# A change to a kernel

A Trainium2 kernel in raw Bass. Each change is traced through the code before it is run; then its result is given, and at the end why.

## The inputs

From the reference program:

~~~python
D_MODEL = 1024
BATCH = 1
SEQ = 512
DEPTH = 2
GRID_W = 64
NUM_MIXERS = 2
HEAD_DIM = 64
MIX_WIDTH = D_MODEL
A_HEADS = MIX_WIDTH // HEAD_DIM
A_WIN_ROWS = 8
A_WIN_COLS = 16
B_Q_HEADS = MIX_WIDTH // HEAD_DIM
B_KV_HEADS = 4
B_QBLK = 128
ROPE_THETA = 10000.0
ROPE_SECTION = HEAD_DIM // 2
PLE_DIM = 256
NORM_EPS = 1e-6
DEPTH_2 = 1
NSA_HEADS = 8
NSA_KV = 2
NSA_REP = NSA_HEADS // NSA_KV
RWKV_HEADS = 8
NSA_WIDTH = NSA_HEADS * HEAD_DIM
RWKV_WIDTH = RWKV_HEADS * HEAD_DIM
MIX_WIDTH_2 = NSA_WIDTH + RWKV_WIDTH
KV_WIDTH = NSA_KV * HEAD_DIM
ROPE_DIM = HEAD_DIM // 4
ROPE_THETA_2 = 500000.0
CMP_BLOCK = 32
CMP_STRIDE = 16
CMP_HIDDEN = 256
SEL_BLOCK = 64
SEL_TOPK = 8
WINDOW = 512
Q_BLOCK = 128
DECAY_RANK = 64
ICLR_RANK = 64
RWKV_SHIFT_WIDTH = 3 * RWKV_WIDTH + DECAY_RANK + ICLR_RANK
IN_SIZES = (NSA_WIDTH, KV_WIDTH, KV_WIDTH, KV_WIDTH, KV_WIDTH, KV_WIDTH, KV_WIDTH,
            3 * NSA_HEADS, NSA_WIDTH, RWKV_SHIFT_WIDTH, RWKV_WIDTH)
RMS_EPS = 1e-6
def setup_inputs(seed=0):
    out = dict(first_inputs(seed))
    for name, value in second_inputs(seed + 1).items():
        if name != "x":
            out[name + "_2"] = value
    return out
def setup_inputs(seed=0):
    import zlib
    import numpy as np
    out = dict(_drawn_inputs(seed))
    spreads = {}
    factors = {'norm_g': 5.456,
     'a_rpb': 6.865,
     'b_q_norm': 8.0,
     'b_k_norm': 8.0,
     'ple_norm_g': 12.869,
     'cmp_pos_k_2': 8.0,
     'cmp_w1_k_2': 3.064,
     'cmp_w2_k_2': 2.768,
     'cmp_pos_v_2': 5.071,
     'decay_up_2': 8.0,
     'k_k_2': 21.249,
     'gn_w_2': 2.815,
     'gn_b_2': 7.459}
    for name, (base, spread) in spreads.items():
        noise = np.random.default_rng([zlib.crc32(name.encode()), seed]).standard_normal(out[name].shape)
        drawn = base * np.exp(spread * noise) if base else spread * noise
        out[name] = __import__('jax').numpy.asarray(drawn.astype(out[name].dtype))
    for name, factor in factors.items():
        out[name] = (out[name] * factor).astype(out[name].dtype)
    return out
~~~

## The kernel

This version passes the check below. Parts that the changes do not touch are left out, as marked.

~~~python
import math
from contextlib import ExitStack
import numpy as np
import concourse.bass as bass
from concourse import mybir
F32 = mybir.dt.float32
F32R = mybir.dt.float32r
BF16 = mybir.dt.bfloat16
I32 = mybir.dt.int32
ALU = mybir.AluOpType
ACT = mybir.ActivationFunctionType
X = mybir.AxisListType.X
P = 128
D = 1024
T = 512
NT = T // P
KB = D // P
# ... lines 18 to 30 left out
    parts, at, n = [], {}, 0
# ... lines 32 to 34 left out
        at[name] = (n, a.shape[1])
# ... lines 36 to 75 left out
def program(nc, A, out):
    ctx = ExitStack()
    with ctx:
# ... lines 79 to 90 left out
        hT = sb2("hT", [P, KB, T], (0, KB * T))
# ... lines 92 to 95 left out
        stat = sb("stat", [P, 640])
# ... lines 97 to 102 left out
        bank = [ctx.enter_context(nc.psum_tensor(f"bank{b}", [P, 512], F32)) for b in range(NBANK)]
        x_kept = nc.dram_tensor("x_kept", [NT, P, D], F32, kind="Internal").ap()
        scratch = nc.dram_tensor("rpb_rows", [16, 1024], F32, kind="Internal").ap()
        def C(name):
            o, n = CAT[name]
            return cst[:, o:o + n]
        def ap(base, dims, off=0):
            return bass.AP(base.tensor, base.offset + off, [list(base.ap[0])] + [list(d) for d in dims])
# ... lines 111 to 113 left out
        ident = C("ident")
# ... lines 115 to 133 left out
        halves, HI, splits = [], {}, []
# ... lines 135 to 197 left out
        filled = sem("filled")
# ... lines 199 to 219 left out
        def S(name):
            if name not in made:
                made[name] = sem(name)
            return made[name]
        order, slot, J, who, nth, count = [], {}, {}, {}, {}, {"a": 0, "v": 0}
        def take(eng, key):
            eng.wait_ge(filled, J[key] + 1)
            return bank[slot[key]]
        given = {"a": 0, "v": 0}
        def give(ins, key):
            given[who[key]] += 1
            assert nth[key] == given[who[key]], (key, nth[key], given)
            ins.then_inc(drained[who[key]], 1)
        def evacuated(eng, key):
            eng.wait_ge(drained[who[key]], nth[key])
        qT = area(0, 4096).rearrange("p (j t) -> p j t", j=8)
        kT = area(4096, 4096).rearrange("p (j t) -> p j t", j=8)
        va = area(8192, 4096).rearrange("p (i n) -> p i n", i=NT)
# ... lines 238 to 240 left out
        ptA = area(16384, 4096).rearrange("p (b e h d) -> p b e h d", b=2, e=2, h=2)
        pA = area(21504, 4096).rearrange("p (b d) -> p b d", b=8)
        ext = area(25600, 1024).rearrange("p (b d) -> p b d", b=2)
        bias = [area(20480, 512), area(20992, 512), area(26624, 512), area(27136, 512)]
# ... lines 245 to 247 left out
        hTf = hT[:, :, :].rearrange("p k t -> p (k t)")
# ... lines 249 to 310 left out
        AR = hT[:, :, :].rearrange("p (j i) t -> p (j i t)", j=4).rearrange("p (j i a t) -> p j i a t", j=4, i=4, a=2)
# ... lines 312 to 325 left out
        mixB = hT[:, :, :].rearrange("p (j h) t -> p j h t", h=2)[:, :, 0, :]
        PC = stat[:, 544:576].rearrange("p (j c) -> p j c", j=4)
# ... lines 328 to 340 left out
        def _(pe):
            def begin(key, consumer, apart=False):
                n = len(order)
                if n >= NBANK:
                    evacuated(pe, order[n - NBANK])
                order.append(key)
                if not apart:
                    opened.append(key)
                slot[key], who[key] = n % NBANK, consumer
                return bank[slot[key]]
            opened = []
            def end(ins, key=None):
                key = key or opened.pop(0)
                J[key] = len(J)
                count[who[key]] += 1
                nth[key] = count[who[key]]
                ins.then_inc(filled, 1)
            def mm(o, l, r, start, stop):
                return nc.tensor.matmul(o, l, r, start=start, stop=stop)
            def need(name):
                n = HI[name]
                pe.wait_ge(raw_loaded[n % NRAW], 16 * (n // NRAW + 1))
            def turn_half(tag, i, hf, src):
                b = begin((tag, i, hf), "v")
                for q in range(4):
                    o = (4 * hf + q) * P
                    ins = nc.tensor.transpose(b[:, q * P:(q + 1) * P], src[:, o:o + P], ident)
# ... lines 368 to 372 left out
            def need3(name):
                pe.wait_ge(s_wlo, splits.index(HI[name]) + 1)
            def used3(name):
                half_last[HI[name]] = len(J) - 1
            def three(o, left, right, start, stop):
                mm(o, left[0], right[0], start, False)
                mm(o, left[0], right[1], False, False)
                return mm(o, left[1], right[0], False, stop)
# ... lines 381 to 416 left out
            def out_proj(tag, l):
# ... lines 418 to 420 left out
                for n in range(4):
# ... lines 422 to 430 left out
                    if n == 0:
                        pe.wait_ge(s_p[l], 16 * NT)
                        for k in range(2):
                            b = begin(("pT", l, k), "v")
                            for i in range(NT):
                                ins = nc.tensor.transpose(b[:, i * P:(i + 1) * P], p_tm[:, i, k * P:(k + 1) * P], ident)
# ... lines 437 to 461 left out
            end(nc.tensor.transpose(b[:, 0:P], vrow[:, :], ident))
# ... lines 463 to 482 left out
            def scoresA(j):
                for hf in range(2):
                    b = [begin(("AS", 4 * j + 2 * hf + e), "v") for e in range(2)]
                    last = [None, None]
                    for m in range(2):
                        t = 2 * hf + m
                        for e in range(2):
                            q, k = qT[64 * e:64 * e + 64, j, :], kT[64 * e:64 * e + 64, j, :]
                            l = q[:, P * t:P * t + P]
                            r = k[:, P * t:P * t + 256] if t < 3 else ap(k, [(384, 2), (1, P)])
                            last[e] = mm(b[e][:, m * 256:(m + 1) * 256], l, r, True, True)
                    for ins in last:
                        end(ins)
# ... lines 496 to 522 stand in the diff
                if j < 8:
                    scoresA(j)
# ... lines 525 to 530 stand in the diff
            act = act3("norm1")
            for n in range(10):
                need3(("B", n))
                if n == 0:
                    head("norm1", lambda i, ready: tm3(("B", 0, i), "a", W3(("B", 0)), i, 0, act, ready=ready))
                elif n < 6:
                    for i in range(NT):
                        tm3(("B", n, i), "a", W3(("B", n)), i, 0, act)
                else:
                    for s in range(2):
                        fm3(("B", n, s), "v", ("B", n), s * P, act)
                used3(("B", n))
            for i in range(NT):
                pe.wait_ge(S("B_rope"), i + 1)
                pe.wait_ge(S("B_rope_k"), i + 1)
                for hf in range(2):
                    b = begin(("BqT", i, hf), "a")
                    for q in range(4):
                        o = (4 * hf + q) * P
                        ins = nc.tensor.transpose(b[:, q * P:(q + 1) * P], qB[:, i, o:o + P], ident)
                    end(ins)
                b = begin(("BkT", i), "a")
                for g in range(4):
                    ins = nc.tensor.transpose(b[:, g * P:(g + 1) * P], kD[:, i, g * P:(g + 1) * P], ident)
                end(ins)
            evacuated(pe, ("BkT", NT - 1))
            def scoresB(s):
                for m in range(4):
                    j, i, e = s // 2, 2 * (s % 2) + m // 2, 64 * (m % 2)
                    b = begin(("BS", 4 * s + m), "a")
                    end(mm(b[:, :], qT[e:e + 64, j, i * P:(i + 1) * P], kTB[e:e + 64, j // 2, :], True, True))
            def transB(s):
                for m in range(4):
# ... lines 564 to 566 left out
                    for k in range(4):
                        ins = nc.tensor.transpose(b[:, k * P:(k + 1) * P], pB[u % 8][:, k * P:(k + 1) * P], ident)
                    end(ins)
            def pvB(s):
# ... lines 571 to 573 left out
                for k in range(4):
                    for e in range(2):
                        ins = mm(b[64 * e:64 * e + 64, 0:256], vB[:, k, g * 64:g * 64 + 64], ptB[:, s % 2, e, k, :],
# ... lines 577 to 612 left out
            for n, name in enumerate(("W1K", "W1V")):
# ... lines 614 to 617 left out
                for ii in range(16):
                    ins = mm(b[0:64, 0:256], fl[:, n, ii * 64:ii * 64 + 64], W((name, ii // 8))[:, ii % 8, :],
# ... lines 620 to 623 left out
                if n == 0:
                    evacuated(pe, "bg")
                    b = begin("bgT", "a")
                    for i in range(NT):
                        ins = nc.tensor.transpose(b[:, i * 24:i * 24 + 24], thC[0:24, 0, i * P:(i + 1) * P],
                                                  ident[0:24, 0:24])
                    end(ins)
            pe.wait_ge(S("C_rope"), 4)
            for i in range(NT):
                for name, src in (("qp", q2), ("qr", q2r)):
                    b = begin((name, i), "a")
                    for j in range(4):
                        ins = nc.tensor.transpose(b[:, j * P:(j + 1) * P], src[:, i, j * P:(j + 1) * P], ident)
                    end(ins)
                b = begin(("kz", i), "a")
                for m in range(4):
                    ins = nc.tensor.transpose(b[:, m * P:(m + 1) * P], kd[:, i, m // 2, (m % 2) * P:(m % 2) * P + P], ident)
# ... lines 641 to 643 left out
            for m in range(4):
                ins = nc.tensor.transpose(b[:, m * 64:m * 64 + 64], hid_t[:, m // 2, (m % 2) * P:(m % 2) * P + P],
                                          ident[0:64, 0:64])
            end(ins)
            def scores_c(i):
                b = begin(("cs", i), "v")
                for h in range(8):
                    ins = mm(b[:, h * 32:h * 32 + 32], qTp[:, h // 2, i * P:(i + 1) * P], kcz[:, h // 4, h % 2, :],
                             True, True)
                end(ins)
            def trans_c(i):
                pe.wait_ge(S("C_pc"), i + 1)
                b = begin(("ct", i), "a")
                for g in range(2):
                    ins = nc.tensor.transpose(b[:, g * P:(g + 1) * P], smC[:, i % 2, g * P:(g + 1) * P], ident)
# ... lines 659 to 669 left out
            for blk in range(2):
                ins = mm(b[0:64, 0:64], w2[:, 0, blk, :], hid[:, 0, blk * 64:blk * 64 + 64], blk == 0, blk == 1)
            end(ins)
            b = begin("vcmp", "v")
            for g in range(2):
                for blk in range(2):
                    ins = mm(b[0:32, g * 64:g * 64 + 64], hid[:, 1, blk * 64 + g * 32:blk * 64 + g * 32 + 32],
# ... lines 677 to 691 left out
            def scoresN(s):
                bs = []
                for m in range(4):
                    j, i, brs, e = cell(s, m)
                    n, nb, es = (i + 1) * P, len(brs), slice(64 * e, 64 * e + 64)
                    b = begin(("NS", 4 * s + m), "a")
                    k = ap(kz[es, brs[0], j // 2, e, :], [(2048, nb), (1, n)])
                    mm(b[:, 0:nb * n].rearrange("p (b n) -> p b n", b=nb), qTr[es, j, i * P:(i + 1) * P], k, True, False)
                    bs.append(b)
                for m, b in enumerate(bs):
                    j, i, brs, e = cell(s, m)
                    nb = len(brs)
                    end(mm(ap(b[:, :], [((i + 1) * P, nb), (1, P)], i * P), identb[:, :],
                           ap(causalb[:, :], [(0, nb), (1, P)]), False, True))
            def transN(s):
                for m in range(4):
# ... lines 708 to 711 left out
                    for k in range(len(brs) * (i + 1)):
                        ins = nc.tensor.transpose(b[:, k * P:(k + 1) * P], pN[u % 8][:, k * P:(k + 1) * P], ident)
                    end(ins)
            def pvN(s):
# ... lines 716 to 720 left out
                for e in range(2):
                    mm(b[64 * e:64 * e + 64, 0:w], vcz[:, g, (2 * j + e) % 4, :], pTc[:, g, t0:t0 + w], True, False)
                for c in range(2):
                    _, i, brs, _ = cell(s, 2 * c)
                    o = i * P - t0
                    for q in range(len(brs) * (i + 1)):
                        br, k = brs[q // (i + 1)], q % (i + 1)
                        for e in range(2):
                            ins = mm(b[64 * e:64 * e + 64, o:o + P], vS[:, k, br, g * 64:g * 64 + 64],
# ... lines 730 to 748 left out
            def head_sums(key, src):
                b = begin(key, "v")
                for i in range(NT):
                    for j in range(4):
                        c = (4 * i + j) * 2
                        ins = mm(b[:, c:c + 2], src[:, j, i * P:(i + 1) * P], C("heads"), True, True)
                end(ins)
            def spread(key, j):
                b = begin((key, j), "v")
                for i in range(NT):
                    o = (4 * i + j) * P
                    ins = nc.tensor.transpose(b[:, i * P:(i + 1) * P], bx[:, o:o + P], ident)
# ... lines 761 to 763 left out
            for j in range(4):
                b = begin(("W", j), "a")
                end(mm(b[:, :], wa[0:64, j * P:(j + 1) * P], wdad[0:64, :], True, True))
            for j in range(4):
                b = begin(("A_", j), "a")
                end(mm(b[:, :], wa[64:128, j * P:(j + 1) * P], wdad[64:128, :], True, True))
# ... lines 770 to 879 left out
            def state_outputs(i):
                b = begin(("Y2", i), "v")
                for c in range(2):
                    for h in range(8):
                        e, j = 64 * (h % 2), h // 2
                        o = j * P + 64 * c
                        ins = mm(b[e:e + 64, o:o + 64], Sst[e:e + 64, (2 * i + c) % 4, j * 64:j * 64 + 64],
                                 RHO[e:e + 64, j, 64 * c:64 * c + 64], True, True)
                end(ins)
            def token_major(i):
                ti = slice(i * P, (i + 1) * P)
                for n, src in enumerate((lambda j: AR[:, j, i, 0, :], lambda j: aF[:, j, ti], lambda j: iP[:, j, ti],
                                         lambda j: vF[:, j, ti])):
                    b = begin(("tm", i, n), "a")
                    for j in range(4):
                        ins = nc.tensor.transpose(b[:, j * P:(j + 1) * P], src(j), ident)
                    end(ins)
            def values(i):
                evacuated(pe, ("tm", i, 3))
                evacuated(pe, ("gr", i, 1, 1))
                b = begin(("X", i), "a")
                for h in range(8):
                    for cs in halves_c:
                        ins = mm(b[cs, h * CH:h * CH + CH], BX[cs, i % 2, h, 2, :], vtm[cs, h * 64:h * 64 + 64], True, True)
                end(ins)
            def turned(i):
                evacuated(pe, ("Q4", i))
                b = begin(("QT", i), "a")
                for h in range(8):
                    for cs in halves_c:
                        ins = mm(b[cs, h * CH:h * CH + CH], Qb[cs, h, :], C("ident64")[cs, :], True, True)
                end(ins)
            co = {}
            def out_part(half, n, i, pieces=4):
# ... lines 914 to 922 left out
                for k in range(k0, k0 + pieces):
                    ins = mm(b[:, :], src[:, k, i * P:(i + 1) * P], w[:, k, :], k == 0, k == 3)
# ... lines 925 to 927 left out
            def mean_job(i):
                evacuated(pe, ("Y2", i))
                b = begin(("gm", i), "v")
                end(mm(b[:, :].rearrange("p (j t) -> p j t", j=4), C("headmean"), yF[:, :, i * P:(i + 1) * P], True, True))
            def square_job(i):
                pe.wait_ge(S("R_gsq"), i + 1)
                b = begin(("gs", i), "v")
                for j in range(4):
                    ins = mm(b[:, 2 * j:2 * j + 2], sqg[:, j * P:(j + 1) * P], C("heads"), True, True)
                end(ins)
            def spread_job(i):
                pe.wait_ge(S("R_gx"), i + 1)
                b = begin(("gb", i), "v")
                for j in range(4):
                    ins = nc.tensor.transpose(b[:, j * P:(j + 1) * P], bxg[:, j * P:(j + 1) * P], ident)
# ... lines 943 to 948 left out
            values(0)
# ... lines 950 to 974 left out
            for i in range(1, NT):
# ... lines 976 to 985 left out
                values(i)
# ... lines 987 to 1033 left out
        def _(act):
# ... lines 1035 to 1042 left out
            def copy(o, i, scale=1.0):
                return nc.scalar.activation(o, i, ACT.Copy, scale=scale)
            nsq = [0]
            def square(tag, i, col, junk=junk):
# ... lines 1047 to 1049 left out
                nc.scalar.activation(junk, x[:, i, :], ACT.Square, accum_out=stat[:, col + i:col + i + 1])\
# ... lines 1051 to 1058 left out
            def high(upto):
                while split[0] < len(splits) and splits[split[0]] <= upto:
                    n = splits[split[0]]
                    act.wait_ge(raw_loaded[n % NRAW], 16 * (n // NRAW + 1))
                    if split[0] >= NHI:
                        act.wait_ge(filled, half_last[splits[split[0] - NHI]] + 1)
# ... lines 1065 to 1083 left out
            def high_pair(j):
                nc.scalar.activation(rounded(o_high[:, T * j:T * j + T]), hT[:, j, :], ACT.Copy)\
# ... lines 1086 to 1098 left out
            def drain_v(n, i):
                key = ("Av", n, i)
                b = take(act, key)
                give(copy(va[:, i, 256 * (n - 8):256 * (n - 7)], b[:, 0:256]), key)
# ... lines 1103 to 1108 left out
            for n in AORD[1:]:
                high(HI[("A", n)] + 1)
# ... lines 1111 to 1123 left out
                else:
                    for s in range(2):
                        k = 2 * (n - 12) + s
                        b = take(act, ("A", n, s))
                        if k >= 2:
                            act.wait_ge(drained["v"], nth[("A", 12 + (k - 2) // 2, (k - 2) % 2)])
                        nc.scalar.activation(th[:, k % 2, :], b[:, :], ACT.Tanh, scale=0.5).then_inc(S("A_tanh"), 1)
            high(HI[("AO", 1)])
            def expA(j):
                for u in range(4 * j, 4 * j + 4):
                    evacuated(act, ("AS", u))
                    act.wait_ge(S("A_min"), u + 1)
# ... lines 1136 to 1145 stand in the diff
                        act.wait_ge(filled, J[("AO_", j - 2)] + 1)
                    give(copy(ptA[:, j % 2, u % 2, (u % 4) // 2, :], b[:, :]), key)
            def high_out(j):
                evacuated(act, ("AO_", j))
                high_pair(j)
            for j in range(8 + 2):
                if j < 8:
                    expA(j)
                if 1 <= j < 9:
# ... lines 1155 to 1159 left out
            def ple(l, tag, col, after):
# ... lines 1161 to 1165 left out
                for n in (1, 2, 3):
                    high(HI[(tag, n)] + 1)
# ... lines 1168 to 1172 left out
                def drain(n, i):
# ... lines 1174 to 1178 left out
                    give(nc.scalar.activation(thp[:, u % 4, :], b[:, 0:256], ACT.Tanh, scale=0.5), key)
                head(f"ple{l}", HI[("PG", l, 0)], lambda i: drain(0, i))
                for n in (1, 2, 3):
                    high(HI[("PG", l, n)] + 1)
# ... lines 1183 to 1194 left out
            ple(0, "AO", 4, square1)
# ... lines 1196 to 1207 left out
            head("norm1", HI[("B", 0)], lambda i: drain_B(0, i))
            for n in range(1, 10):
                high(HI[("B", n)] + 1)
# ... lines 1211 to 1213 left out
                else:
                    for s in range(2):
# ... lines 1216 to 1219 left out
                        nc.scalar.activation(th[:, k % 2, :], b[:, :], ACT.Tanh, scale=0.5).then_inc(S("B_tanh"), 1)
            high(HI[("BO", 1)])
# ... lines 1222 to 1229 left out
            for s in range(16 + 2):
                if s < 16:
                    for u in range(4 * s, 4 * s + 4):
# ... lines 1233 to 1235 left out
                        if u >= 8:
                            act.wait_ge(filled, J[("BT", u - 8)] + 1)
                        c = 128 + u % 8
                        give(nc.scalar.activation(pB[u % 8], b[:, :], ACT.Exp, bias=stat[:, c:c + 1],
                                                  accum_out=stat[:, c + 8:c + 9]), key)
                if 1 <= s < 17:
                    for m in range(4):
                        key = ("BT", 4 * (s - 1) + m)
                        b = take(act, key)
                        if s >= 3:
                            act.wait_ge(filled, J[("BO_", s - 3)] + 1)
# ... lines 1247 to 1265 left out
            for i in range(NT):
                nc.scalar.activation(x[:, i, :], x[:, i, :], ACT.Copy, scale=stat[:, 32 + i:33 + i])\
                  .then_inc(S("x_fin"), 1)
            def tanhs(keys, name, first=0):
                for k, key in enumerate(keys, first):
# ... lines 1271 to 1273 left out
                    nc.scalar.activation(thC[:, k % 2, :], b[:, :], ACT.Tanh, scale=0.5).then_inc(S(name), 1)
# ... lines 1275 to 1277 left out
            high(HI["Csel"])
# ... lines 1279 to 1283 left out
            high(HI[("Cq", 0)])
            keys_values(0, "sel")
            for n in range(2):
                high(HI[("Cq", n)] + 1)
# ... lines 1288 to 1292 left out
            high(HI["Cbg"])
            keys_values(1, "win")
            b = take(act, "bg")
            give(nc.scalar.activation(thC[0:24, 0, :], b[0:24, :], ACT.Tanh, scale=0.5), "bg")
            for n in range(2):
                b = take(act, ("hid", n))
                nc.scalar.activation(thh[:, n, :], b[0:64, 0:256], ACT.Tanh, scale=0.5).then_inc(S("C_thh"), 1)
# ... lines 1300 to 1302 left out
            high(HI[("Cog", 0)])
            act.wait_ge(S("C_clear"), 3)
            for i in range(NT):
# ... lines 1306 to 1311 left out
                for e in range(2):
                    es = slice(64 * e, 64 * e + 64)
# ... lines 1314 to 1317 left out
            high(HI[("Cog", 1)])
            def exp_c(i):
                act.wait_ge(S("C_cs"), i + 1)
                nc.scalar.activation(smC[:, i % 2, :], smC[:, i % 2, :], ACT.Exp).then_inc(S("C_ce"), 1)
# ... lines 1322 to 1336 left out
            high(HI[("R", 2)])
            for s in range(NSTEP + 1):
                if s < NSTEP:
                    for m in range(4):
# ... lines 1341 to 1346 left out
                        if u >= 8:
                            act.wait_ge(filled, J[("NT", u - 8)] + 1)
                        for q in range(len(brs)):
                            c = 584 + 2 * (u % 8) + q
                            ins = nc.scalar.activation(pN[u % 8][:, q * n:q * n + n], b[:, q * n:q * n + n], ACT.Exp,
                                                       bias=stat[:, c:c + 1], accum_out=stat[:, c + 16:c + 17])
                        give(ins, key)
                if s >= 1:
                    for m in range(4):
# ... lines 1356 to 1359 left out
                        if s >= 3:
                            act.wait_ge(filled, J[("NO", s - 3)] + 1)
# ... lines 1362 to 1364 left out
            def fetch(ss):
                for s in ss:
# ... lines 1367 to 1369 left out
                    if s % 2 == 0:
                        high(HI[("R", s // 2)] + 1)
# ... lines 1372 to 1379 left out
            for j in range(4):
                key = ("W", j)
                b = take(act, key)
                give(nc.scalar.activation(lw[:, j, :], b[:, :], ACT.Tanh, bias=stat[:, 576 + j:577 + j], scale=0.5), key)
            for j in range(4):
                key = ("A_", j)
                b = take(act, key)
                give(nc.scalar.activation(aF[:, j, :], b[:, :], ACT.Tanh, bias=stat[:, 580 + j:581 + j], scale=0.5), key)
# ... lines 1388 to 1392 left out
            for j in range(4):
                act.wait_ge(S("R_cum"), j + 1)
                nc.scalar.activation(iP[:, j, :], cum[:, j, :], ACT.Exp, scale=-1.0).then_inc(S("R_P"), 1)
                nc.scalar.activation(lw[:, j, :], lw[:, j, :], ACT.Exp).then_inc(S("R_P"), 1)
                nc.scalar.activation(cum[:, j, :], cum[:, j, :], ACT.Exp).then_inc(S("R_P"), 1)
            fetch([2, 3, 8, 9, 10, 11])
            high(HI[("Rg", 1)])
# ... lines 1400 to 1454 left out
        def _(dve):
            chain = [0]
            def link(ins):
                chain[0] += 1
                ins.then_inc(s_v, 1)
                dve.wait_ge(s_v, chain[0])
            TT, TS, STT = nc.vector.tensor_tensor, nc.vector.tensor_scalar, nc.vector.scalar_tensor_tensor
            def rsqrt(y, v, t):
                link(TS(y.bitcast(I32), v.bitcast(I32), 1, None, ALU.arith_shift_right))
                link(TS(y.bitcast(I32), y.bitcast(I32), -1.0, RSQRT_MAGIC, ALU.mult, ALU.add))
                for _ in range(3):
                    link(STT(t, y, -0.5, y, ALU.mult, ALU.mult))
                    link(TT(t, t, v, ALU.mult))
                    link(STT(y, t, 1.5, y, ALU.add, ALU.mult))
            def rstd_tile(tag, col, i):
                dve.wait_ge(S("ss_" + tag), i + 1)
                v, y = stat[:, col + i:col + i + 1], stat[:, 32 + i:33 + i]
                t, h = stat[:, 36 + i:37 + i], stat[:, 40 + i:41 + i]
                TS(h, v, -0.5 / D, -0.5 * EPS, ALU.mult, ALU.add).then_inc(S("half_variance"), 1)
                halves_made[0] += 1
                link(TS(v, v, 1.0 / D, EPS, ALU.mult, ALU.add))
                link(TS(y.bitcast(I32), v.bitcast(I32), 1, None, ALU.arith_shift_right))
                link(TS(y.bitcast(I32), y.bitcast(I32), -1.0, RSQRT_MAGIC, ALU.mult, ALU.add))
                dve.wait_ge(S("half_variance"), halves_made[0])
                for _ in range(3):
                    link(TS(t, y, h, y, ALU.mult, ALU.mult))
                    link(TS(y, t, 1.5, y, ALU.add, ALU.mult))
                return y
            halves_made = [0]
            def scale_tile(tag, col, i):
                y = rstd_tile(tag, col, i)
                if i >= 2:
                    dve.wait_ge(filled, J[(tag, i - 2, 1)] + 1)
# ... lines 1488 to 1535 left out
            def gates(keys, name, dst):
                for k, key in enumerate(keys):
# ... lines 1538 to 1543 left out
            nc.vector.tensor_copy(identb[:, :], ident).then_inc(S("bf16_constants"), 1)
            nc.vector.tensor_copy(causalb[:, :], C("causal")).then_inc(S("bf16_constants"), 1)
            dve.wait_ge(S("bias_edge"), 4)
            def frontA(j):
                for u in range(4 * j, 4 * j + 4):
                    hf, h = (u % 4) // 2, 2 * j + u % 2
                    key = ("AS", u)
                    dve.wait_ge(s_bias, 3 * h + 3)
                    b = take(dve, key)
                    if j >= 2:
                        dve.wait_ge(filled, J[("AT", u - 8)] + 1)
                    c = 64 + 2 * (u % 8)
                    def lowest(m, w):
                        return nc.vector.tensor_tensor_reduce(
                            pA[:, u % 8, 256 * m:256 * m + 256], b[:, 256 * m:256 * m + 256], w, -1.0, 3.0e38,
# ... lines 1559 to 1577 stand in the diff
                key = (tag, n, i)
                b = take(dve, key)
                xs = x[:, i, w * n:w * n + w]
                give(TT(xs, xs, b[:, 0:w], ALU.add), key)
                evacuated(dve, key)
            def ple(l, tag, col, after):
                for i in range(NT):
                    add_proj(tag, 0, i, 256)
                for k in range(2):
# ... lines 1587 to 1614 left out
            ple(0, "AO", 4, lambda last: norm_after("norm1", 8, last))
# ... lines 1616 to 1632 left out
            ssq = stat[:, 160:240].rearrange("p (i h) -> p i h", i=NT)
# ... lines 1634 to 1641 left out
            link(TS(stat[:, 160:240], stat[:, 160:240], 1.0 / HD, EPS, ALU.mult, ALU.add))
            rsqrt(stat[:, 240:320], stat[:, 160:240], stat[:, 320:400])
            evacuated(dve, ("B", 4, 3))
            def rope(src, nh, col, tabs, i, a, b, last):
                v = ap(src, [(64, nh), (1, 64)])
                link(TT(v, v, ap(stat[:, col:col + nh], [(1, nh), (0, 64)]), ALU.mult))
# ... lines 1648 to 1672 left out
            def outB(s):
                key = ("BO_", s)
                ts = slice(256 * (s % 2), 256 * (s % 2) + 256)
                b = take(dve, key)
                give(STT(hT[:, s // 2, ts], b[:, 0:256], 0.5, G[:, s // 2, ts], ALU.mult, ALU.mult), key)
            for s in range(16):
                if s >= 3:
                    outB(s - 3)
                for u in range(4 * s, 4 * s + 4):
# ... lines 1682 to 1684 left out
                    nc.vector.tensor_reduce(stat[:, 128 + u % 8:129 + u % 8], b[:, :], X, ALU.max, negate=True)\
                        .then_inc(S("B_max"), 1)
                for m in range(0, 4, 2):
# ... lines 1688 to 1690 left out
                    link(nc.vector.reciprocal(stat[:, c + 8:c + 10], stat[:, c:c + 2]))
                    for v in (u, u + 1):
                        c = 144 + v % 8
                        TS(pB[v % 8], pB[v % 8], stat[:, c:c + 1], None, ALU.mult).then_inc(S("B_probs"), 1)
            for s in (13, 14, 15):
                outB(s)
            def final_norm(last):
# ... lines 1698 to 1703 left out
                v, y, t = stat[:, 16:20], stat[:, 32:36], stat[:, 36:40]
                link(TS(v, v, 1.0 / D, EPS, ALU.mult, ALU.add))
# ... lines 1706 to 1708 left out
                v2, y2 = stat[:, 20:24], stat[:, 44:48]
                link(TT(v2, v2, y, ALU.mult))
                link(TT(v2, v2, y, ALU.mult))
                link(TS(v2, v2, 1.0 / D, EPS, ALU.mult, ALU.add))
                rsqrt(y2, v2, stat[:, 48:52])
# ... lines 1714 to 1750 left out
            def gatesC(keys, name, dst, first=0):
                for k, key in enumerate(keys, first):
# ... lines 1753 to 1756 left out
            for n, (src, dst) in enumerate(((q2, q2r), (kd, kd))):
# ... lines 1758 to 1760 left out
                def tabs(name):
                    return ap(C(name), [(8, NT), (0, 8), (1, 8)])
# ... lines 1763 to 1772 left out
            link(TS(gt[:, :, :], gt[:, :, :], 0.5, 0.5, ALU.mult, ALU.add))
# ... lines 1774 to 1800 left out
            def softmax_c(i):
                if i >= 2:
                    dve.wait_ge(filled, J[("ct", i - 2)] + 1)
# ... lines 1804 to 1806 left out
                give(TT(s, b[:, 0:256].rearrange("p (h c) -> p h c", h=8),
                        ap(C("cmpneg"), [(0, 8), (1, 32)], 32 * i), ALU.add), key)
                evacuated(dve, key)
                mx, sm, sc = stat[:, 416:424], stat[:, 424:432], stat[:, 432:440]
                link(nc.vector.tensor_reduce(mx, s, X, ALU.max))
                TT(s, s, ap(mx, [(1, 8), (0, 32)]), ALU.subtract).then_inc(S("C_cs"), 1)
                dve.wait_ge(S("C_ce"), i + 1)
                link(nc.vector.tensor_reduce(sm, s, X, ALU.add))
                link(nc.vector.reciprocal(sm, sm))
                link(TT(sc, sm, ap(gt[:, i, :], [(3, 8)]), ALU.mult))
                link(TT(s, s, ap(C("cmpok"), [(0, 8), (1, 32)], 32 * i), ALU.mult))
# ... lines 1818 to 1862 left out
            TS(stat[:, 576:584], vec[:, V0["w0"]:V0["w0"] + 8], 0.5, None, ALU.mult).then_inc(S("R_half"), 1)
# ... lines 1864 to 1887 left out
            give(TS(stat[:, 448:480], b[:, 0:32], 1e-24, None, ALU.max), "ks")
            evacuated(dve, "ks")
            rsqrt(stat[:, 480:512], stat[:, 448:480], stat[:, 512:544])
            bx3 = bx.rearrange("p (s d) -> p s d", d=64)
            nc.vector.tensor_copy(bx3, ap(stat[:, 480:512], [(1, 32), (0, 64)])).then_inc(S("R_kx"), 1)
# ... lines 1893 to 1900 left out
            for j in range(4):
                link(TT(aF[:, j, :], aF[:, j, :], kk[:, j, :], ALU.mult))
# ... lines 1903 to 1915 left out
            for j in range(4):
# ... lines 1917 to 1920 left out
                else:
                    dve.wait_ge(filled, J[("rg", 3)] + 1)
# ... lines 1923 to 1951 left out
            def spread_of(i):
                key = ("gs", i)
                b = take(dve, key)
                give(TS(stat[:, 448:456], b[:, 0:8], 1.0 / HD, GN_EPS, ALU.mult, ALU.add), key)
                evacuated(dve, key)
                rsqrt(stat[:, 480:488], stat[:, 448:456], stat[:, 512:520])
                nc.vector.tensor_copy(bxg.rearrange("p (s d) -> p s d", d=64), ap(stat[:, 480:488], [(1, 8), (0, 64)]))\
                    .then_inc(S("R_gx"), 1)
            def finish(i):
# ... lines 1961 to 1966 left out
                for j in range(4):
                    ts = slice(i * P, (i + 1) * P)
# ... lines 1969 to 1973 left out
            def gate(i):
                dve.wait_ge(S("R_y"), 4 * i + 4)
                ts = slice(i * P, (i + 1) * P)
                STT(mixB[:, :, ts], yF[:, :, ts], 0.5, Gr[:, :, ts], ALU.mult, ALU.mult).then_inc(S("R_done"), 1)
            def masks(i):
                for jj in range(2):
                    for e in range(2):
# ... lines 1981 to 1983 left out
                        TT(ap(AE[:, h0, :], [(256, 2), (CH, 2), (1, CH)]), ap(b[:, :], [(256, 2), (0, 2), (1, CH)]),
                           ap(C("a16e16"), [(0, 2), (CH, 2), (1, CH)]), ALU.mult).then_inc(S("R_gram"), 1)
                        give(TT(ap(BX[:, i % 2, h0, 1, :], [(512, 2), (1, 3 * CH)]), ap(b[:, :], [(256, 2), (1, 3 * CH)], CH),
                                ap(C("gram"), [(0, 2), (1, 3 * CH)]), ALU.mult), key)
                for e in range(2):
                    key = ("gd", i, e)
                    b = take(dve, key)
                    give(TT(ap(mD[:, e, :], [(2 * CH, 4), (1, CH)]), b[:, 0:256].rearrange("p (j t) -> p j t", j=4),
                            ap(C("a16t"), [(0, 4), (1, CH)]), ALU.mult), key)
                dve.wait_ge(S("R_gram"), 4 * i + 4)
                TT(Qa[:, :, :], mA, ap(C("ident64"), [(0, 8), (1, CH)]), ALU.add).then_inc(S("R_q1"), 1)
            def maps(i):
                for c in range(2):
# ... lines 1997 to 1999 left out
                    TT(MT[:, c, :, :], b[:, :, 0:CH], ap(C("ident64"), [(0, 4), (1, CH)]), ALU.add)
# ... lines 2001 to 2081 left out
        def _(pool):
# ... lines 2083 to 2089 left out
            def lower(n0, n1=None):
                for n in range(n0, (n0 if n1 is None else n1) + 1):
                    if n in splits:
                        pool.wait_ge(s_whi, splits.index(n) + 1)
                        m = halves[n][1][0] * halves[n][1][1]
                        r = raw_slot(n)[:, 0:m]
                        nc.gpsimd.tensor_tensor(rounded(r), r, read_back(high_slot(n)[:, 0:m]), ALU.subtract)\
                            .then_inc(s_wlo, 1)
# ... lines 2098 to 2106 left out
            def low_pair(l, j):
                pool.wait_ge(S("o_high"), 8 * l + j + 1)
                nc.gpsimd.tensor_tensor(rounded(hT[:, j, :]), hT[:, j, :], read_back(o_high[:, T * j:T * j + T]), ALU.subtract)\
# ... lines 2110 to 2115 left out
            lower(0)
# ... lines 2117 to 2122 left out
            lower(1)
# ... lines 2124 to 2126 left out
            pool.dma_start(wa[64:128, :], A["iclr_up_2"][0]).then_inc(s_small, 16)
            pool.wait_ge(S("squares_done"), NT)
            for i in range(4):
                nc.gpsimd.memset(bias[i][0:64, 256:384], NEG).then_inc(S("bias_edge"), 1)
            pool.wait_ge(s_scr, 16)
            load_bias(0)
            load_bias(1)
            lower(2, HI[("A", 12)])
            pool.wait_ge(s_cst, 16)
# ... lines 2136 to 2142 stand in the diff
                o = bias[h % 4]
                def rev(lo, hi, jj):
                    return ap(ext[lo:hi, h % 2, :], [(-1, 32), (-64, 8)], 511 - jj)
                def jk(v, c):
                    return v[:, c:c + 256].rearrange("p (j k) -> p j k", k=8)
                nc.gpsimd.tensor_tensor(jk(o, 0), rev(0, 128, 8), jk(mask, 0), ALU.add).then_inc(s_bias, 1)
                pool.wait_ge(s_bias, 3 * h + 1)
                nc.gpsimd.tensor_tensor(o[0:64, 384:512].rearrange("p (j k) -> p j k", k=8),
                                        ap(ext[0:64, h % 2, :], [(-1, 16), (-64, 8)], 511 - 8),
# ... lines 2152 to 2160 left out
            for l in range(2):
                for j in range(2 if l == 0 else 0, 7):
                    low_pair(l, j)
                evacuated(pool, ("AO_", 7) if l == 0 else ("BO_", 15))
# ... lines 2165 to 2176 left out
                a = HI[("AO" if l == 0 else "BO", 2)]
                lower(a, HI[("PG", l, 0)])
                low_tiles(f"ple{l}")
                if l == 0:
                    lower(HI[("PG", 0, 1)], HI[("B", 0)])
                    low_tiles("norm1")
                    lower(HI[("B", 1)], HI[("BO", 1)])
                else:
                    lower(HI[("PG", 1, 1)], HI["Ckv"])
                    for hf, i in ((0, 0), (0, 3), (1, 0)):
                        low_half("norm2", i, hf, 4 * hf + i + 1)
                    lower(HI["Csel"])
            nc.gpsimd.memset(kcz[:, :, :, :], 0.0).then_inc(S("C_clear"), 1)
            nc.gpsimd.memset(vcz[:, :, :, :], 0.0).then_inc(S("C_clear"), 1)
            lower(HI[("Cq", 0)])
            nc.gpsimd.memset(kz[:, :, :, :, :], 0.0).then_inc(S("C_clear"), 1)
            lower(HI[("Cq", 1)], HI[("R", 2)])
            for m, s in enumerate(RORD):
                if s % 2 == 0 and s != 12:
                    lower(HI[("R", s // 2)] + 1)
# ... lines 2197 to 2201 left out
            lower(HI[("Rg", 1)])
# ... lines 2203 to 2205 left out
        def _(sp):
# ... lines 2207 to 2209 left out
            for n, (src, (k, m)) in enumerate(halves):
# ... lines 2211 to 2213 left out
                if n >= NRAW:
                    sp.wait_ge(filled, half_last[n - NRAW] + 1)
                dst = raw_slot(n)[:, 0:k * m].rearrange("p (k m) -> p k m", k=k)
                sp.dma_start(dst, src).then_inc(raw_loaded[n % NRAW], 16)
                if n == HI[("Cq", 1)]:
# ... lines 2219 to 2221 left out
                for l, tag in enumerate(("AO", "BO")):
                    if n == HI[(tag, 3)]:
# ... lines 2224 to 2226 left out
            sp.wait_ge(filled, half_last[HI[("Rg", 1)]] + 1)
# ... lines 2228 to 2257 left out
~~~

## The check

Each version is built for the chip and then run in the instruction-level simulator with its race detector on. The run must end, and the outputs must be finite and agree with the reference within bounds. A version can fail by a data race, a semaphore race, a deadlock, NaN or inf, wrong values, a read of memory that it has not written, or a refusal by the build. The simulator fills memory that was never written with NaN and refuses most reads of bytes that still belong to an earlier tile.

## Change 1, to the kernel above

~~~diff
--- before.py
+++ after.py
@@ -496,27 +496,35 @@
             def transA(j):
                 for u in range(4 * j, 4 * j + 4):
                     pe.wait_ge(S("A_exp"), u + 1)
-                    b = begin(("AT", u), "a")
+                    b = begin(("AT", u), "v" if u % 4 == 3 else "a")
                     for o in range(0, 4 * P, P):
                         ins = nc.tensor.transpose(b[:, o:o + P], pA[:, u % 8, o:o + P], ident)
                     end(ins)
             def pvA(j):
                 evacuated(pe, ("AT", 4 * j + 3))
-                for name in ("AZ", "AO_"):
-                    b = begin((name, j), "v")
-                    def keys(kt, h):
-                        return va[:, kt, h * 64:h * 64 + 64] if name == "AO_" else C("ones64")
-                    for t in range(3):
-                        for c in range(2):
-                            o = (2 * (t % 2) + c) * P
-                            for e in range(2):
-                                mm(b[64 * e:64 * e + 64, 64 + t * P:64 + (t + 1) * P], keys(t + c, 2 * j + e),
-                                   ptA[:, j % 2, e, t // 2, o:o + P], c == 0, c == 1)
-                    for kt, q, o in ((3, 448, 3 * P), (0, 0, 2 * P + 64)):
+                evacuated(pe, ("AT", 4 * j + 2))
+                b = begin(("AO_", j), "v")
+                def values(kt, h):
+                    return va[:, kt, h * 64:h * 64 + 64]
+                for t in range(3):
+                    for c in range(2):
+                        o = (2 * (t % 2) + c) * P
                         for e in range(2):
-                            ins = mm(b[64 * e:64 * e + 64, q:q + 64], keys(kt, 2 * j + e), ptA[:, j % 2, e, 1, o:o + 64],
-                                     True, True)
-                    end(ins)
+                            mm(b[64 * e:64 * e + 64, 64 + t * P:64 + (t + 1) * P], values(t + c, 2 * j + e),
+                               ptA[:, j % 2, e, t // 2, o:o + P], c == 0, c == 1)
+                for kt, q, o in ((3, 448, 3 * P), (0, 0, 2 * P + 64)):
+                    for e in range(2):
+                        ins = mm(b[64 * e:64 * e + 64, q:q + 64], values(kt, 2 * j + e), ptA[:, j % 2, e, 1, o:o + 64],
+                                 True, True)
+                end(ins)
+            def spreadA(j):
+                pe.wait_ge(S("A_spread"), j + 1)
+                b = begin(("AZ", j), "v")
+                for t in range(3):
+                    nc.tensor.transpose(b[:, 64 + t * P:64 + (t + 1) * P], hT[:, j, t * P:(t + 1) * P], ident)
+                for q, o in ((448, 0), (0, 64)):
+                    ins = mm(b[:, q:q + 64], hT[:, j, 3 * P:], ident[:, o:o + 64], True, True)
+                end(ins)
             evacuated(pe, ("A", 7, 1))
             evacuated(pe, ("Av", 11, 3))
             for j in range(8 + 2):
@@ -525,6 +533,7 @@
                 if 1 <= j < 9:
                     transA(j - 1)
                 if j >= 2:
+                    spreadA(j - 2)
                     pvA(j - 2)
             out_proj("AO", 0)
             ple(0, "norm1")
@@ -1136,10 +1145,12 @@
                     for m in range(2):
                         c = 64 + 2 * (u % 8) + m
                         p = pA[:, u % 8, 256 * m:256 * m + 256]
-                        ins = nc.scalar.activation(p, p, ACT.Exp, bias=stat[:, c:c + 1], scale=-1.0)
+                        s = 80 + 8 * (j % 2) + 2 * (2 * (u % 4 // 2) + m) + u % 2
+                        ins = nc.scalar.activation(p, p, ACT.Exp, bias=stat[:, c:c + 1], scale=-1.0,
+                                                   accum_out=stat[:, s:s + 1])
                     ins.then_inc(S("A_exp"), 1)
             def ptA_copy(j):
-                for u in range(4 * j, 4 * j + 4):
+                for u in range(4 * j, 4 * j + 3):
                     key = ("AT", u)
                     b = take(act, key)
                     if j >= 2:
@@ -1559,19 +1570,34 @@
                             ALU.add, ALU.min, stat[:, c + m:c + m + 1])
                     lowest(0, bias[h % 4][:, 0:256]).then_inc(S("A_min"), 1)
                     give(lowest(1, bias[h % 4][:, 256 * hf:256 * hf + 256]), key)
+            def sumsA(j):
+                dve.wait_ge(S("A_exp"), 4 * j + 4)
+                s = stat[:, 80 + 8 * (j % 2):88 + 8 * (j % 2)]
+                r = stat[:, 96 + 8 * (j % 2):104 + 8 * (j % 2)]
+                link(nc.vector.reciprocal(r, s))
+                nc.vector.tensor_copy(hT[:, j, :].rearrange("p (s d) -> p s d", d=64), ap(r, [(1, 8), (0, 64)]))\
+                    .then_inc(S("A_spread"), 1)
+            def last_copyA(j):
+                key = ("AT", 4 * j + 3)
+                b = take(dve, key)
+                if j >= 2:
+                    dve.wait_ge(filled, J[("AO_", j - 2)] + 1)
+                give(nc.vector.tensor_copy(ptA[:, j % 2, 1, 1, :], b[:, :]), key)
             def outA(j):
                 key = ("AZ", j)
                 b = take(dve, key)
                 g, o = G[:, j, :], hT[:, j, :]
-                give(nc.vector.reciprocal(o, b[:, :]), key)
+                give(TT(g, g, b[:, :], ALU.mult), key)
                 evacuated(dve, key)
-                link(TT(g, g, o, ALU.mult))
                 key = ("AO_", j)
                 b = take(dve, key)
                 give(STT(o, b[:, :], 0.5, g, ALU.mult, ALU.mult), key)
             for j in range(8 + 2):
                 if j < 8:
                     frontA(j)
+                if 1 <= j < 9:
+                    sumsA(j - 1)
+                    last_copyA(j - 1)
                 if j >= 2:
                     outA(j - 2)
             def add_proj(tag, n, i, w):
@@ -2136,7 +2162,9 @@
             mask = C("nbr")
             for h in range(16):
                 if h == 2:
-                    lower(HI[("A", 12)] + 1, HI[("AO", 1)])
+                    lower(HI[("A", 12)] + 1, HI[("A", 15)])
+                if h in (8, 12):
+                    lower(HI[("AO", h // 4 - 2)])
                 pool.wait_ge(s_ext[h % 2], 16 * (h // 2 + 1))
                 if h >= 4:
                     evacuated(pool, ("AS", 4 * (h // 2 - 2) + 2 + h % 2))
~~~

### Trace

1. Hunks in order.
 - PE `transA`: bank `("AT", 4j+3)` changes its consumer from "a" to "v".
 - PE `pvA`: one more wait, on AT 4j+2. The ones64 product for AZ is dropped and only AO_ remains.
 - PE `spreadA`: waits `A_spread`, then fills bank AZ from `hT[:, j, :]` with three transposes and two matmuls.
 - PE loop: `spreadA(j - 2)` goes before `pvA(j - 2)`.
 - ACT `expA`: `accum_out` into stat columns 80..95. `ptA_copy` takes three keys.
 - DVE: `sumsA` (stat 80..111, hT slice j), `last_copyA` (`ptA[:, j%2, 1, 1, :]`), and a shorter `outA`.
 - Pool: AO weights 0 and 1 are lowered at h = 8 and h = 12.

2. Does the drained order still match? `give` asserts `nth[key] == given`. PE ends the "v" keys of trip j as AS 4j..4j+3, AT 4(j-1)+3, AZ(j-2), AO_(j-2). DVE gives them in trip j through frontA(j), last_copyA(j-1), outA(j-2) in the same order. Trip 0 has 4 AS only. Trip 1 has 4 AS and AT 3. Trip 8 has AT 31, AZ 6, AO_ 6, and trip 9 has AZ 7, AO_ 7. The "a" side has AT 4(j-1)..+2, which is what `range(4 * j, 4 * j + 3)` takes. The counts agree.

3. Does `pvA` see all of ptA? `evacuated(pe, ("AT", 4 * j + 3))` now covers only DVE's quarter. `evacuated(pe, ("AT", 4 * j + 2))` covers ACT's third copy, and the cumulative drained count covers 4j and 4j+1. The destination for u%4 = 3 is e = 1, h = 1, equal to `ptA[:, j % 2, 1, 1, :]`. Its reuse waits `J[("AO_", j - 2)] + 1`, the last PE reader of that buffer now that AZ no longer reads ptA.

4. Can the banks or waits form a cycle? NBANK stands in left-out lines; PSUM offers 8 banks. With 8, the ten places of a steady trip are AS at 0..3, AT at 4..7, AZ at 8 and AO_ at 9.
 - AZ waits for AS 4j, and AO_ for AS 4j+1, both drained in frontA(j).
 - AT place 4 waits for AT place 6 of the previous trip (ACT), and place 5 for place 7 (DVE, last_copyA(j-2) in trip j-1).
 - Places 6 and 7 wait for AZ(j-3) and AO_(j-3), drained in DVE trip j-1.
 - DVE in trip j needs A_exp 4j for sumsA(j-1), which ACT issued in its trip j-1. It then needs AT 4j-1 from PE trip j, which needs nothing later than DVE trip j's frontA.
 - PE's `A_spread >= j-1` in trip j was raised in DVE trip j-1.
 Every wait points backwards. In trip 2, A_spread >= 1 comes from DVE trip 1.

5. Are the sums complete when read? `sumsA` waits `A_exp` >= 4j+4, and only the m = 1 activation carries the increment. The Trainium skill's ScalarE queue statement (TensorE page) calls ACT strict FIFO, and its PSUM page says engine-attached updates fire on completion. The m = 0 sum is produced by an earlier instruction in that FIFO. The N branch has the same shape, with one `give(ins, key)` after several accumulating activations, though its reader is not printed.
 Overwrite: expA(j) writes the columns of j-2 after `evacuated(act, ("AS", u))`. That needs frontA(j), which follows the linked reciprocal of sumsA(j-2). This is ordered.

6. Columns and layout. Slot = 2*(2*hf + m) + e = 2t + e. For u%4 = 3, m = 1 the slot is 7, giving column 87 on even j and 95 on odd j. Reciprocals go to 96..111. Printed neighbours are 64..79 for minima and 128 upwards for B. Left-out lines might use 80..127; they cannot be checked.
 The copy places 1/Z(t, e) at hT columns 128t + 64e + d. Transposing block t gives partition 64e + d and column query, at bank columns 64 + 128t: exactly the AO_ layout. For t = 3, `ident[:, 0:64]` picks query rows 0..63 into 448..511, and `ident[:, 64:128]` picks rows 64..127 into 0..63, as AO_ does. All 512 columns are written. Each matmul has start True, so no accumulation crosses and a cleared bit does no harm.

7. Is the row sum over 256 keys the same denominator? For t < 3, AO_ uses both key blocks c = 0, 1, so yes. For t = 3 the old AZ used key tile 3 for rows 0..63 and key tile 0 for rows 64..127; the new sum spans both blocks.
 Rows 0..63 with block 0: `memset(bias[i][0:64, 256:384], NEG)` makes exp zero.
 Rows 64..127, columns 384..511: the third bias write stands in the left-out lines. `dve.wait_ge(s_bias, 3 * h + 3)` shows a third operation exists, and the parametrised `rev(lo, hi, jj)` and `jk(v, c)` suggest a whole 256-column masked block. That those columns hold NEG is likely but not shown; otherwise Z for tokens 0..63 would be too large. This is the main open point.

8. hT as staging. sumsA(0) writes slice 0 in DVE trip 1, earlier than outA did. Earlier PE readers are the A projections; DVE has already taken AS 3, whose filled count follows all of them on PE. The fp32 operands are legal for PE. outA writes slice j after `take(dve, ("AZ", j))`, so PE's read is finished. high_pair and low_pair of slice j follow AO_'s drain. Slices of other j are disjoint.

9. `outA`: `TT(g, g, b[:, :], ALU.mult)` has one PSUM and one SBUF input, allowed. `evacuated(dve, key)` waits for it before the STT reads g, so the removed `link` leaves no gap. The r row is rewritten two trips later, after AZ(j-2) was taken, which implies the copy reading it had finished.

10. Pool lowering: h = 8 gives index 0 and h = 12 gives index 1. ACT's `high(HI[("AO", 1)])` precedes expA and needs at most the A weights, lowered at h = 2. PE needs AO lows only in out_proj after the loop, so pool at h = 8 waits only on ACT's finished splits. The sequence stays complete if A 15 is directly before AO 0 in `halves`; AORD stands in left-out lines. The h = 2 start at `("A", 12) + 1` fits gates 12..15 coming last.

11. The local `values` in pvA does not touch the later `values(i)`, and `A_spread` has one incrementer (DVE) and one waiter (PE).

12. Weighing: no race, cycle or illegal operand follows from printed lines. The riskiest new access is DVE's read of the accumulated sums, closed by `dve.wait_ge(S("A_exp"), 4 * j + 4)`. The remaining doubt is the unseen mask for tile 3 and the order of the A weights. The forecast is a pass, with wrong values as the likeliest alternative.

Verdict before the run: it passes the check (chance of passing: 82 in 100).

### Result

The version passed the check. It also gave the right result on a Trainium2 chip.

## Why change 1 passed

A near version failed with a data race:

~~~text
PsumBankConflict: PSUM bank conflict (core 0): PE WRITE(bank5) and the earlier PE WRITE(bank5) both use PSUM bank 5, partitions 0-31, and nothing orders them: the earlier instruction is PE instruction #1053 and engine PE is only synchronized with PE instructions through #1028. PSUM collision: two Tensor Engine matmuls from different row tiles (stationary operands at SBUF partitions 0 and 64, tiling mode 64x128) write the same PSUM bank quadrant (partitions 0-127 and 0-127) without ordering. The PE array runs different row tiles of one tiling mode concurrently; on trn2 this is NRT error 1004 (PSUM_COLLISION) at 4 or more fp32 columns per matmul and silently wrong sums at 1-2 columns.
[cut]
~~~

From that version to this one:

~~~diff
--- before.py
+++ after.py
@@ -523,6 +523,6 @@
                 for t in range(3):
                     nc.tensor.transpose(b[:, 64 + t * P:64 + (t + 1) * P], hT[:, j, t * P:(t + 1) * P], ident)
-                for q, rows_ in ((448, slice(0, 64)), (0, slice(64, P))):
-                    ins = nc.tensor.transpose(b[:, q:q + 64], hT[rows_, j, 3 * P:], ident[rows_, rows_])
+                for q, o in ((448, 0), (0, 64)):
+                    ins = mm(b[:, q:q + 64], hT[:, j, 3 * P:], ident[:, o:o + 64], True, True)
                 end(ins)
             evacuated(pe, ("A", 7, 1))
~~~

The place where it could most easily have broken is the last query block in `spreadA`. Its 128 query rows must be split: rows 0..63 go to bank columns 448..511 and rows 64..127 to columns 0..63.

The near version cut the stationary operand, `hT[rows_, j, 3 * P:]` with `rows_` 0..63 and 64..127. That puts two 64-row operands at SBUF partitions 0 and 64, both writing all 128 partitions of one bank. The message says exactly this: "different row tiles (stationary operands at SBUF partitions 0 and 64, tiling mode 64x128)". The earlier of the two writes is PE instruction #1053, and PE is synchronized with its own instructions only through #1028, so nothing orders the two writes. Disjoint columns do not help, since the collision is per bank and quadrant.

This version keeps all 128 rows in `mm(b[:, q:q + 64], hT[:, j, 3 * P:], ident[:, o:o + 64], True, True)` and selects the queries in the moving operand. Both products use the whole row range, so no two row tiles exist. The values are the same: `ident[:, 0:64]` picks rows 0..63 and `ident[:, 64:128]` picks rows 64..127.

The rule comes from the message and from the Trainium skill's PSUM page. The half-row products in `scoresA` are safe because e = 0 and e = 1 write different banks.

The trace in hindsight. The pass rests mostly on steps 2 to 6: drained order, ptA coverage, bank reuse, the sums' order and the layout. Step 6 recounts correctly, slot 7 giving columns 87 and 95. It checked the last two matmuls for values and written bits but never asked which row tiles write that bank, so the near version's fault was not considered. Steps 4, 6, 7 and 10 rested on left-out lines: NBANK, users of stat 80..127, the third bias write, and the weight order. The result settles these for the values checked: the mask on rows 64..127, columns 384..511, gives the right denominator, and no clash over stat or the weights appeared.

To carry over. When several matmuls or transposes fill one PSUM bank, check the start partition and row count of each stationary operand: half-row operands at partitions 0 and 64 are different row tiles and, unless something orders them, can collide in a shared bank quadrant even at disjoint columns.
